# A change to a kernel

A Trainium2 kernel in raw Bass. Each change is traced through the code before it is run; then its result is given, and at the end why.

## The inputs

From the reference program:

~~~python
D_MODEL = 1024
BATCH = 1
SEQ = 1024
DEPTH = 1
N_MEM = 256
HEAD_DIM = 64
MIX_WIDTH = D_MODEL
NSA_HEADS = (MIX_WIDTH // 2) // HEAD_DIM
NSA_KV_GROUPS = 2
NSA_HPG = NSA_HEADS // NSA_KV_GROUPS
NSA_WIDTH = NSA_HEADS * HEAD_DIM
NSA_KV_WIDTH = NSA_KV_GROUPS * HEAD_DIM
CMP_BLOCK = 32
CMP_STRIDE = 16
CMP_HIDDEN = 2 * HEAD_DIM
SEL_BLOCK = 64
SEL_TOPK = 8
WINDOW = 512
Q_BLOCK = 128
RET_HEADS = (MIX_WIDTH - NSA_WIDTH) // HEAD_DIM
RET_WIDTH = RET_HEADS * HEAD_DIM
RET_CHUNK = 128
ROPE_BASE = 10000.0
PROJ_WIDTH = NSA_WIDTH + 6 * NSA_KV_WIDTH + 3 * NSA_HEADS + 4 * RET_WIDTH
PROJ_SPLIT_POINTS = (NSA_WIDTH, NSA_WIDTH + 6 * NSA_KV_WIDTH,
                     NSA_WIDTH + 6 * NSA_KV_WIDTH + 3 * NSA_HEADS)
MEM_HEADS = 4
MEM_WIDTH = MEM_HEADS * HEAD_DIM
N_GROUPS = 4
EXPERTS_PER_GROUP = 8
N_EXPERTS = N_GROUPS * EXPERTS_PER_GROUP
TOP_K_IN_GROUP = 2
EXPERT_FF = D_MODEL // 4
MOE_BLOCK = 128
EPS = 1e-6
NEG_INF = -1e30
FORCE_SCORE = 1e9
~~~

The reference program's inputs, by name, type and shape:

~~~text
x: float32 [1, 1024, 1024]
mem: float32 [1, 256, 1024]
mix_norm: float32 [1, 1024]
w_in: float32 [1, 1024, 3352]
nsa_q_norm: float32 [1, 64]
nsa_kcmp_norm: float32 [1, 64]
nsa_ksel_norm: float32 [1, 64]
nsa_kwin_norm: float32 [1, 64]
cmp_pos_k: float32 [1, 32, 64]
cmp_pos_v: float32 [1, 32, 64]
cmp_k_w1: float32 [1, 2048, 128]
cmp_k_w2: float32 [1, 128, 64]
cmp_v_w1: float32 [1, 2048, 128]
cmp_v_w2: float32 [1, 128, 64]
nsa_out_norm: float32 [1, 512]
ret_out_norm: float32 [1, 512]
w_out: float32 [1, 1024, 1024]
mem_x_norm: float32 [1, 1024]
mem_kv_norm: float32 [1, 1024]
mem_wq: float32 [1, 1024, 256]
mem_wkv: float32 [1, 1024, 512]
mem_q_norm: float32 [1, 64]
mem_k_norm: float32 [1, 64]
mem_wo: float32 [1, 256, 1024]
ffn_norm: float32 [1, 1024]
router_group_w: float32 [1, 1024, 4]
router_group_b: float32 [1, 4]
router_expert_w: float32 [1, 4, 1024, 8]
router_expert_b: float32 [1, 4, 8]
exp_w_gate: float32 [1, 32, 1024, 256]
exp_w_up: float32 [1, 32, 1024, 256]
exp_w_down: float32 [1, 32, 256, 1024]
~~~

## The kernel

This version passes the check below. Parts that the changes do not touch are left out, as marked.

~~~python
from contextlib import ExitStack
import numpy as np
import concourse.bass as bass
from concourse import mybir
F32 = mybir.dt.float32
F32R = mybir.dt.float32r
BF16 = mybir.dt.bfloat16
I32 = mybir.dt.int32
ALU = mybir.AluOpType
ACT = mybir.ActivationFunctionType
AX = mybir.AxisListType
P = 128
D = 1024
S = 1024
KT = D // P
NT = S // P
HD = 64
NH = 8
# ... lines 19 to 23 left out
NC = 64
# ... lines 25 to 34 left out
ROWS_RING = 5
AHEAD = 5
STEPS = 3
# ... lines 38 to 43 left out
EPS = 1e-6
# ... lines 45 to 59 left out
    def __init__(self, eng, sem, base=0):
        self.eng, self.sem, self.base, self.n = eng, sem, base, 0
# ... lines 62 to 73 left out
def bc(ap, shape):
    return ap.to_broadcast(shape)
def heads(ap, n=NH):
    return ap.rearrange("p (h d) -> p h d", h=n)
# ... lines 78 to 80 left out
def phase_project(nc, m, io):
    with ExitStack() as st:
        sem = phase_semaphores(nc, m)
        sb = lambda n, s, d=F32: st.enter_context(nc.sbuf_tensor(n, s, d))
        ps = lambda n: st.enter_context(nc.psum_tensor(n, [P, 512], F32))
        x = sb("x", [P, D])
        junk = sb("junk", [P, D], BF16)
# ... lines 88 to 91 left out
        rq, rk, t1, t2, qn = [sb(n, [P, 512]) for n in "rq rk t1 t2 qn".split()]
# ... lines 93 to 96 left out
        qT = sb("qT", [P, 512])
# ... lines 98 to 103 left out
        stat = sb("stat", [P, 12])
        pw = sb("pw", [P, 12])
# ... lines 106 to 108 left out
        pj = [ps("pj0"), ps("pj1")]
# ... lines 110 to 125 left out
        xv = io["x"].rearrange("(t p) d -> t p d", p=P)
        rv = io["rope"].rearrange("(t p) n -> t p n", p=P)
        ocv = m.oc_d.rearrange("(t p) d -> t p d", p=P)
        with nc.Block() as block:
# ... lines 130 to 243 left out
            def _(pool):
# ... lines 245 to 248 left out
                def root_x(i):
# ... lines 250 to 252 left out
                    nc.gpsimd.tensor_tensor(xr[:], xms[:], m.mhalf[:, 0:1], ALU.pow).then_inc(s["xrs"], 1)
                def split(i):
                    pool.wait_ge(s["evac"], 5 * i + 5)
                    for b, t in enumerate((m.ksT, m.kwT)):
                        nc.gpsimd.tensor_copy(t[:, :, bass.ts(i, P)], kt[:, b]).then_inc(s["split"], 1)
                        pool.wait_ge(s["split"], 4 * i + 2 * b + 1)
                        nc.gpsimd.tensor_tensor(t[HD:P, :, bass.ts(i, P)], kt[HD:P, b], t[HD:P, :, bass.ts(i, P)],
                                                ALU.subtract).then_inc(s["split"], 1)
                        pool.wait_ge(s["split"], 4 * i + 2 * b + 2)
                def body(i, last):
# ... lines 263 to 270 left out
                    nc.gpsimd.tensor_tensor(pw[:], stat[:], m.mhalf[:, 0:12], ALU.pow).then_inc(s["rs"], 1)
# ... lines 272 to 274 left out
                    nc.gpsimd.tensor_tensor(ypw[:], ystat[:, 0:8], m.mhalf[:, 0:8], ALU.pow).then_inc(s["yrs"], 1)
# ... lines 276 to 286 left out
            def _(dve):
# ... lines 288 to 298 left out
                def mean_x(i):
                    dve.wait_ge(s["sq"], i + 1)
                    nc.vector.tensor_scalar(xms[:], ssx[:], 1.0 / D, EPS, ALU.mult, ALU.add).then_inc(s["xms"], 1)
                def body(i, last):
# ... lines 303 to 325 left out
                    nc.vector.tensor_scalar(stat[:], stat[:], 1.0 / HD, EPS, ALU.mult, ALU.add).then_inc(s["ms"], 1)
                    dve.wait_ge(s["rs"], i + 1)
                    nc.vector.tensor_tensor(heads(qn[:]), heads(raw[:, Q, :]),
                                            bc(pw[:, 0:8].unsqueeze(2), [P, NH, HD]), ALU.mult).then_inc(s["qn"], 1)
                    if i:
                        dve.wait_ge(s["split"], 4 * i)
# ... lines 332 to 358 left out
                    nc.vector.tensor_tensor(sg[:], yc[:], t1[:], ALU.mult).then_inc(s["out"], 1)
# ... lines 360 to 449 left out
def phase_keys(nc, m, io):
    T = 2
    with ExitStack() as st:
        sem = phase_semaphores(nc, m)
        sb = lambda n, s, d=F32: st.enter_context(nc.sbuf_tensor(n, s, d))
        ps = lambda n: st.enter_context(nc.psum_tensor(n, [P, 512], F32))
# ... lines 456 to 461 left out
        stat = sb("cstat", [NC, 2])
        pw = sb("cpw", [NC, 2])
# ... lines 464 to 476 left out
        pj = [ps("mpj0"), ps("mpj1")]
        s = {n: sem("k_" + n) for n in (
            "late_in blk hid sig act out ms rs kn cturned chain wkv_in mem_in ssq mms mrs normed turned evac "
            "projected kraw kready cleared").split()}
        with nc.Block() as block:
            @block.sync
            def _(sp):
                sp.dma_start(mem, io["mem"].rearrange("(t p) d -> p t d", p=P)).then_inc(s["mem_in"], 16)
# ... lines 485 to 491 stand in the diff
            def _(act):
                def gates(a):
# ... lines 494 to 511 left out
                for t in range(T):
                    act.wait_ge(s["projected"], t + 1)
                    nc.scalar.activation(kv[:, t], pj[t][:], ACT.Copy).then_inc(s["kraw"], 1)
# ... lines 515 to 530 left out
            def _(pool):
                pool.wait_ge(s["mms"], 1)
                nc.gpsimd.tensor_tensor(mpw[:, 0:T], mstat[:, T:2 * T], m.mhalf[:, 0:T], ALU.pow).then_inc(s["mrs"], 1)
# ... lines 534 to 537 left out
                nc.gpsimd.tensor_tensor(mpw[:], mstat[:], m.mhalf[:, 0:4 * T], ALU.pow).then_inc(s["mrs"], 1)
                pool.wait_ge(s["ms"], 1)
                nc.gpsimd.tensor_tensor(pw[0:NCR], stat[0:NCR], m.mhalf[0:NCR, 0:2], ALU.pow).then_inc(s["rs"], 1)
            @block.vector
            def _(dve):
# ... lines 543 to 576 left out
                dve.wait_ge(s["late_in"], 32)
# ... lines 578 to 585 left out
                nc.vector.tensor_scalar(mstat[:], mstat[:], 1.0 / HD, EPS, ALU.mult, ALU.add).then_inc(s["mms"], 1)
# ... lines 587 to 597 left out
                nc.vector.tensor_scalar(stat[0:NCR], stat[0:NCR], 1.0 / HD, EPS, ALU.mult, ALU.add).then_inc(s["ms"], 1)
# ... lines 599 to 602 left out
                for dup in range(2):
                    nc.vector.tensor_tensor(kn[0:NCR, :, dup, :], kc[0:NCR],
                                            bc(pw[0:NCR].unsqueeze(2), [NCR, NG, HD]), ALU.mult).then_inc(s["kn"], 1)
# ... lines 606 to 660 left out
    eng.dma_start(m.down[slot].rearrange("p (c n) -> p c n", n=RUN),
                  io["w_exp"][e][n:].rearrange("c p n -> p c n")).then_inc(m.down_sem[slot], 16)
# ... lines 663 to 668 stand in the diff
        sb = lambda n, s, d=F32: st.enter_context(nc.sbuf_tensor(n, s, d))
        ps = lambda n: st.enter_context(nc.psum_tensor(n, [P, 512], F32))
        qT = sb("sq", [P, NT, 512])
        sc = [sb(f"ssc{b}", [P, 512]) for b in range(2)]
        pT = [sb(f"spT{b}", [P, 4, P]) for b in range(2)]
        mx, den = [[sb(f"s{n}{b}", [P, NH]) for b in range(2)] for n in ("mx", "den")]
# ... lines 675 to 682 left out
        s = {n: sem("s_" + n) for n in (
            "scored nmax expd probs turned evac outed taken imped impt notsel nturned nevac chain cleared kept").split()}
        qs = [sem(f"s_q{i}") for i in range(NT)]
        first_sel = (8 * 64) // P
        m.first_sel = first_sel
        with nc.Block() as block:
            @block.sync
            def _(sp):
                for i in range(NT):
                    sp.dma_start(qT[:, i, :], m.q_d[i]).then_inc(qs[i], 16)
# ... lines 693 to 698 stand in the diff
                        sp.wait_ge(s["kept"], 16 * i)
                    sp.dma_start(m.oc_d[i * P:(i + 1) * P, 0:512], ocmp[i % 2][:]).then_inc(s["kept"], 16)
                sp.wait_ge(s["kept"], 16 * NT)
            @block.tensor
            def _(pe):
                def scores(i):
                    pe.wait_ge(qs[i], 16)
                    if i >= 2:
                        pe.wait_ge(s["expd"], i - 1)
# ... lines 708 to 755 left out
            def _(act):
                def exponentials(i):
# ... lines 758 to 761 left out
                    for h in range(NH):
                        c = slice(h * NC, (h + 1) * NC)
                        last = nc.scalar.activation(sc[i % 2][:, c], sp_[i % 2][:, c], ACT.Exp, bias=mx[i % 2][:, h:h + 1],
                                                    accum_out=den[i % 2][:, h:h + 1])
                    last.then_inc(s["expd"], 1)
                def unchosen(n):
                    act.wait_ge(s["nturned"], n + 1)
                    nc.scalar.activation(m.notselT[0:NSEL, n], nt[0:NSEL, 0:NG * P].rearrange("p (g q) -> p g q", g=NG),
                                         ACT.Copy).then_inc(s["nevac"], 1)
                act.wait_ge(s["cleared"], 1)
                exponentials(0)
                for i in range(NT):
# ... lines 774 to 778 left out
                    nc.scalar.activation(pT[i % 2][:], tp[i % 2][:].rearrange("p (k q) -> p k q", k=4),
                                         ACT.Copy).then_inc(s["evac"], 1)
                    act.wait_ge(s["outed"], i + 1)
                    if i >= 2:
                        act.wait_ge(s["kept"], 16 * (i - 1))
                    nc.scalar.activation(ocmp[i % 2][:], oc[i % 2][:], ACT.Copy).then_inc(s["taken"], 1)
# ... lines 785 to 788 left out
            def _(dve):
# ... lines 790 to 794 left out
                def finish(i):
                    dve.wait_ge(s["expd"], i + 1)
# ... lines 797 to 802 left out
                    nc.vector.tensor_tensor(b, b, bc(d[:].unsqueeze(2), [P, NH, NC]), ALU.mult).then_inc(s["probs"], 1)
# ... lines 804 to 833 left out
def phase_attend(nc, m, io):
    units = list(attention_units())
    before = list(m.taken)
    with ExitStack() as st:
        sem = phase_semaphores(nc, m)
        sb = lambda n, s, d=F32: st.enter_context(nc.sbuf_tensor(n, s, d))
        qT = sb("aq", [P, 4, 2, P])
        qhi, qlo = [[sb(f"aq{n}{b}", [P, NH, P], F32R) for b in range(2)] for n in ("hi", "lo")]
        ocmp = [sb(f"aoc{b}", [P, 512]) for b in range(2)]
        probs = [sb(f"ap{b}", [P, S]) for b in range(2)]
        pT = [sb(f"apT{b}", [P, NT, P]) for b in range(2)]
# ... lines 845 to 852 stand in the diff
        s = {n: sem("a_" + n) for n in (
            "scored nmax expd turned evac0 evac1 valued read ms rs out oout chain q_in qsplit").split()}
        oc_in = [sem("a_oc0"), sem("a_oc1")]
# ... lines 856 to 860 left out
        ocv = m.oc_d.rearrange("(t p) d -> t p d", p=P)
        U = len(units)
        PER = 2 * NH
        with nc.Block() as block:
            @block.sync
            def _(sp):
                def store(i):
# ... lines 868 to 886 stand in the diff
                    i, h, branch, k0, n = units[u]
                    if u % PER == 0:
                        pe.wait_ge(s["qsplit"], 2 * (i + 1))
                    if u >= 2:
                        pe.wait_ge(s["expd"], u - 1)
# ... lines 892 to 912 left out
                def turn(u):
                    pe.wait_ge(s["expd"], u + 1)
# ... lines 915 to 944 left out
            def evacuate(eng, copy, u, parity, sem_):
# ... lines 946 to 954 left out
            def _(act):
                def softmax(u):
# ... lines 957 to 961 left out
                        act.wait_ge(s["rs"], i - 1)
                    nc.scalar.activation(probs[u % 2][:, 0:n * P], sc[u % 2][:, 0:n * P], ACT.Exp,
# ... lines 964 to 971 stand in the diff
                    if u >= 2:
                        evacuate(act, lambda o, a: nc.scalar.activation(o, a, ACT.Copy), u - 2, 0, s["evac0"])
# ... lines 974 to 980 stand in the diff
                    nc.gpsimd.tensor_copy(qhi[i % 2][:], q).then_inc(s["qsplit"], 1)
# ... lines 982 to 988 stand in the diff
                    nc.gpsimd.tensor_tensor(pw[:], stat[:], m.mhalf[:, 0:8], ALU.pow).then_inc(s["rs"], 1)
            @block.vector
            def _(dve):
                done = Chain(dve, s["chain"])
                def maximum(u):
                    n = units[u][4]
                    dve.wait_ge(s["scored"], u + 1)
                    nc.vector.tensor_reduce(nmax[:, u % 4:u % 4 + 1], sc[u % 2][:, 0:n * P], AX.X, ALU.max,
# ... lines 997 to 1009 left out
                STEPS = 6
                def finish(i, step):
# ... lines 1012 to 1022 left out
                    elif step == 3:
                        done(nc.vector.tensor_tensor(t2[:], t1[:], t1[:], ALU.mult))
                    elif step == 4:
                        done(nc.vector.tensor_reduce(stat[:], heads(t2[:]), AX.X, ALU.add))
                        nc.vector.tensor_scalar(stat[:], stat[:], 1.0 / HD, EPS, ALU.mult,
                                                ALU.add).then_inc(s["ms"], 1)
                    elif step == 5:
                        dve.wait_ge(s["rs"], i + 1)
                        done(nc.vector.tensor_tensor(heads(t1[:]), heads(t1[:]), bc(pw[:].unsqueeze(2), [P, NH, HD]),
                                                     ALU.mult))
# ... lines 1033 to 1044 stand in the diff
                        evacuate(dve, lambda o, a: nc.vector.tensor_copy(o, a), u - 2, 1, s["evac1"])
                    i, since = divmod(u - 2, PER)
                    if i >= 1 and since == 0:
                        gates(i - 1)
                    elif i >= 1 and since <= STEPS:
                        finish(i - 1, since)
AGE = dict(A=0, B=1, C=2, D=3, E=4, F=5)
ORDER = "EFDCBA"
TURNS = dict(A=2, B=2, C=1, D=2, E=1, F=2)
def phase_mix(nc, m, io, out):
    steps = [[(X, st - AGE[X]) for X in ORDER if 0 <= st - AGE[X] < NT] for st in range(NT + 5)]
    use, f = {}, 0
    for step in steps:
        for X, t in step:
            use[X, t] = f
            f += TURNS[X]
# ... lines 1061 to 1069 stand in the diff
        h1, h3, junk = sb("xh1", [P, D]), sb("xh3", [P, D]), sb("xjunk", [P, D], BF16)
        pr = sb("xpr", [P, MH, NMEM])
        big, e8, key, km = [sb("x" + n, [P, c]) for n, c in (("big", NE), ("e8", EG), ("key", EG), ("km", 1))]
        qraw, qn, q2, om = [sb("x" + n, [P, 256]) for n in "qraw qn q2 om".split()]
        turned_to = {X: sb("xT" + X, [P, n, P]) for X, n in dict(A=8, B=8, C=2, D=8, E=2, F=8).items()}
        nm, den, rden, stq, pwq = [sb("x" + n, [P, 4]) for n in "nm den rden stq pwq".split()]
        ssA, msA, rsA, ssE, msE, rsE = [sb("x" + n, [P, 1]) for n in "ssA msA rsA ssE msE rsE".split()]
        sc = ps("xsc", 1024)
        tp = [ps("xtp0"), ps("xtp1")]
        pj = [ps("xpj0"), ps("xpj1")]
# ... lines 1080 to 1114 stand in the diff
                        sp.wait_ge(s["mmE"], 2 * NT)
                        load_expert(sp, m, io, 3 * EG, 3)
                sp.wait_ge(s["h3out"], 16 * NT)
                sp.wait_ge(s["kept"], 16 * NT)
                sp.wait_ge(s["late_in"], 16)
            @block.tensor
            def _(pe):
                def turn(X, t):
                    f = use[X, t]
                    src = dict(A=lambda k: o[t % 2][:, k * P:(k + 1) * P], B=lambda k: h1[:, k * P:(k + 1) * P],
                               C=lambda k: qn[:, k * P:(k + 1) * P],
# ... lines 1126 to 1132 stand in the diff
                    for j in range(TURNS[X]):
                        if f + j >= 2:
# ... lines 1135 to 1144 left out
                def product(X, t):
                    pe.wait_ge(s["evac"], use[X, t] + TURNS[X])
                    if X in "AE":
                        first, second = (t, max(0, t - AGE["E"] + 1)) if X == "A" else (min(NT, t + AGE["E"]), t)
                        if first:
                            pe.wait_ge(s["x1"], 2 * first)
# ... lines 1151 to 1155 left out
                    elif X == "B":
# ... lines 1157 to 1159 left out
                        if f_before:
                            pe.wait_ge(s["lg"], min(NT, f_before))
                        dense(X, t, qb[:, 0:256], lambda k: m.wq[:, k, :], 256, KT)
                    elif X == "F":
# ... lines 1164 to 1166 left out
                        if t:
                            pe.wait_ge(s["lg"], t)
                        dense(X, t, qb[:, 0:36], lambda k: wr[:, k, :], 36, KT)
                    elif X == "C":
                        if t:
                            pe.wait_ge(s["expd"], MH * t)
# ... lines 1173 to 1176 left out
                    elif X == "D":
                        if t:
                            pe.wait_ge(s["om"], t)
# ... lines 1180 to 1194 left out
            def _(act):
                counts = dict(A=(s["mmA"], 2), B=(s["mmB"], 1), C=(s["mmC"], 1), D=(s["mmD"], 1), E=(s["mmE"], 2), F=(s["mmF"], 1))
                def evac(X, t):
# ... lines 1198 to 1201 left out
                    for j in range(TURNS[X]):
                        act.wait_ge(s["turned"], f + j + 1)
                        k = 4 if TURNS[X] == 2 else 2
                        nc.scalar.activation(turned_to[X][:, 4 * j:4 * j + k, :],
                                             tp[(f + j) % 2][:, 0:k * P].rearrange("p (k q) -> p k q", k=k), ACT.Copy,
                                             scale=m.mqgain[:] if X == "C" else 1.0).then_inc(s["evac"], 1)
# ... lines 1208 to 1217 stand in the diff
                    elif X == "C":
                        act.wait_ge(s["nmax"], t + 1)
                        for h in range(MH):
                            nc.scalar.activation(pr[:, h, :], sc[:, h * NMEM:(h + 1) * NMEM], ACT.Exp,
                                                 bias=nm[:, h:h + 1], accum_out=den[:, h:h + 1]).then_inc(s["expd"], 1)
# ... lines 1223 to 1225 left out
                for st, step in enumerate(steps):
# ... lines 1227 to 1237 left out
                    for X in "CB":
                        if X in todo:
# ... lines 1240 to 1245 stand in the diff
                            ms, rs, a, b, n = dict(A=(s["msA"], s["rsA"], msA, rsA, 1), B=(s["msB"], s["rsB"], stq, pwq, 4),
                                                   E=(s["msE"], s["rsE"], msE, rsE, 1))[X]
                            pool.wait_ge(ms, t + 1)
                            nc.gpsimd.tensor_tensor(b[:], a[:], m.mhalf[:, 0:n], ALU.pow).then_inc(rs, 1)
            @block.vector
            def _(dve):
                done = Chain(dve, s["chain"])
                def residual(t, mm, mark):
# ... lines 1254 to 1260 stand in the diff
                    done(nc.vector.scalar_tensor_tensor(k, src, mx, m.c("pref8")[:, 0:n], ALU.is_equal, ALU.mult))
                    done(nc.vector.tensor_reduce(km[:], k, AX.X, ALU.max))
                    done(nc.vector.tensor_scalar(out, k, km[:], None, ALU.is_equal))
                def choose(t):
                    dve.wait_ge(s["lg"], t + 1)
                    if t == 0:
                        dve.wait_ge(s["late_in"], 16)
                    G, E = m.lg[:, t, 0:4], m.lg[:, t, 4:36].rearrange("p (g e) -> p e g", g=4)
                    hottest(G, m.gmax[:, t:t + 1], 4, key[:, 0:4], m.ghot[:, t, :])
                    done(nc.vector.tensor_tensor(big[:].rearrange("p (g e) -> p e g", g=4), E,
                                                 bc(m.ghot[:, t, :].unsqueeze(1), [P, EG, 4]), ALU.mult))
                    done(nc.vector.tensor_reduce(e8[:], big[:].rearrange("p (g e) -> p e g", g=4), AX.X, ALU.add))
                    hottest(e8[:], m.top[:, 0, t:t + 1], EG, key[:], m.ehot[:, 0, t, :])
                    done(nc.vector.scalar_tensor_tensor(e8[:], m.ehot[:, 0, t, :], TAKEN, e8[:], ALU.mult, ALU.add))
# ... lines 1275 to 1281 stand in the diff
                        dve.wait_ge(s["w_in"], 64)
# ... lines 1283 to 1289 stand in the diff
                        done(nc.vector.tensor_tensor(q2[:], qraw[:], qraw[:], ALU.mult))
                        done(nc.vector.tensor_reduce(stq[:], heads(q2[:], MH), AX.X, ALU.add))
                        nc.vector.tensor_scalar(stq[:], stq[:], 1.0 / HD, EPS, ALU.mult, ALU.add).then_inc(s["msB"], 1)
# ... lines 1293 to 1295 left out
                        nc.vector.tensor_tensor(heads(qn[:], MH), heads(qraw[:], MH),
                                                bc(pwq[:].unsqueeze(2), [P, MH, HD]), ALU.mult).then_inc(s["qn"], 1)
                    elif X == "C":
                        dve.wait_ge(s["mmC"], t + 1)
                        if t:
                            dve.wait_ge(s["expd"], MH * t)
                        nc.vector.tensor_reduce(nm[:], heads(sc[:], MH), AX.X, ALU.max, negate=True
                                ).then_inc(s["nmax"], 1)
                    elif X == "D":
# ... lines 1305 to 1307 left out
                        nc.vector.tensor_tensor(heads(om[:], MH), heads(ov[:, 0:256], MH),
                                                bc(rden[:].unsqueeze(2), [P, MH, HD]), ALU.mult).then_inc(s["om"], 1)
                    elif X == "E":
                        residual(t, s["mmE"], s["x2"])
                        dve.wait_ge(s["sqE"], t + 1)
                        nc.vector.tensor_scalar(msE[:], ssE[:], 1.0 / D, EPS, ALU.mult, ALU.add).then_inc(s["msE"], 1)
                        dve.wait_ge(s["w_in"], 64)
                        dve.wait_ge(s["rsE"], t + 1)
                        if t:
# ... lines 1317 to 1327 stand in the diff
                            dve.wait_ge(s["expd"], MH * (t + 1))
                            done(nc.vector.reciprocal(rden[:], den[:]))
                    todo = dict(step)
# ... lines 1331 to 1337 left out
def phase_route(nc, m, io):
    with ExitStack() as st:
        sem = phase_semaphores(nc, m)
        sb = lambda n, s, d=F32: st.enter_context(nc.sbuf_tensor(n, s, d))
        ps = lambda n, w=512: st.enter_context(nc.psum_tensor(n, [P, w], F32))
# ... lines 1343 to 1359 left out
        s = {n: sem("r_" + n) for n in "gs d both counted placed rhot hit ihot mapped keyed ranked laned picked named chain".split()}
        PART = NT // 2
        flat = lambda t: t[:].rearrange("p k t -> p (k t)")
        with nc.Block() as block:
# ... lines 1364 to 1390 left out
                nc.tensor.matmul(pp[:, 0:256], m.c("before"), rows, start=True, stop=False)
# ... lines 1392 to 1412 left out
            def _(dve):
# ... lines 1414 to 1422 left out
                tt(gs[:], m.lg[:, :, 0:4], bc(m.gmax[:].unsqueeze(2), [P, NT, 4]), ALU.subtract).then_inc(s["gs"], 1)
# ... lines 1424 to 1489 left out
                tt(hits[:], bc(m.c("item").unsqueeze(1), [P, 2 * NT, MAXI]),
                   bc(flat(item).unsqueeze(2), [P, 2 * NT, MAXI]), ALU.is_equal).then_inc(s["hit"], 1)
                for b in range(2 * NT // PART):
                    c = slice(b * PART, (b + 1) * PART)
                    tt(rhot[:, c], bc(m.c("iota").unsqueeze(1), [P, PART, P]),
                       bc(flat(row)[:, c].unsqueeze(2), [P, PART, P]), ALU.is_equal).then_inc(s["rhot"], 1)
# ... lines 1496 to 1508 left out
def phase_experts(nc, m, io, out):
    with ExitStack() as st:
        sem = phase_semaphores(nc, m)
        sb = lambda n, s, d=F32: st.enter_context(nc.sbuf_tensor(n, s, d))
        ps = lambda n, w=512: st.enter_context(nc.psum_tensor(n, [P, w], F32))
        idx, to = [[sb(f"e{n}{j}", [P, 1], I32) for j in range(k)] for n, k in (("idx", ROWS_RING), ("to", STEPS))]
        mark, omark, ymark, bmark, zero, idle = [
            sb(n, [P, 1], I32) for n in "emark eomark eymark ebmark ezero eidle".split()]
        xg, y = m.xg, m.y
# ... lines 1518 to 1533 left out
        s = {n: sem("e_" + n) for n in (
            "idx turned xT0 xT1 gated silu h hturned hT down y mark omark ymark bmark chain whot weighed cleared to "
            "listed").split()}
        got = [sem(f"e_got{k}") for k in range(ROWS_RING)]
        kept, back = [[sem(f"e_{n}{j}") for j in range(STEPS)] for n in ("kept", "back")]
# ... lines 1539 to 1581 left out
        with nc.Block() as block:
            @block.sync
            def _(sp):
# ... lines 1585 to 1587 left out
                def load(wait, n, experts, part):
                    chosen = [(slot, expert(at)) for slot, at in experts]
                    sp.wait_ge(s[wait], n)
                    for slot, e in chosen:
                        part(sp, m, io, e, slot)
# ... lines 1593 to 1613 left out
            def _(pool):
# ... lines 1615 to 1625 left out
                    nc.gpsimd.tensor_tensor(mark[:], idx[k][:], idx[k][:], ALU.add).then_inc(s["mark"], 1)
# ... lines 1627 to 1630 left out
                def bring(b, j, other=None):
# ... lines 1632 to 1634 left out
                    elif j >= STEPS:
                        pool.wait_ge(kept[k], 16 * (used(b, j) - 1))
                    if other is not None:
                        pool.wait_ge(kept[(k + 1) % STEPS], other)
# ... lines 1639 to 1641 left out
                    nc.gpsimd.tensor_copy(to[k][:], row_of(b, j)).then_inc(s["to"], 1)
                    pool.wait_ge(s["to"], n + 1)
                    nc.gpsimd.tensor_tensor(bmark[:], to[k][:], to[k][:], ALU.add).then_inc(s["bmark"], 1)
                    nc.gpsimd.indirect_dma_start(y[k][:], None, rows_out, bass.IndirectOffsetOnAxis(to[k][:], 0),
                                                 bounds_check=S - 1, oob_is_err=False).then_inc(back[k], 16)
                def add(b, j):
# ... lines 1648 to 1653 left out
                    nc.gpsimd.indirect_dma_start(rows_out, bass.IndirectOffsetOnAxis(to[k][:], 0), y[k][:], None,
                                                 bounds_check=S - 1, oob_is_err=False).then_inc(kept[k], 16)
# ... lines 1656 to 1689 left out
                for j in range(STEPS):
                    at = place(0, j, ROWS_RING)
                    pool.wait_ge(got[at], 16 * (last + turn(0, j, ROWS_RING) + (1 if j == 0 else 0)))
                    pool.wait_ge(kept[j], 16 * (last + used(0, j)))
                for k in range(ROWS_RING):
                    if k not in [place(0, j, ROWS_RING) for j in range(STEPS)]:
                        pool.wait_ge(got[k], 16 * len(range(k, FIXED, ROWS_RING)))
            @block.tensor
            def _(pe):
                def turn_x(b, j):
                    k = place(b, j, ROWS_RING)
                    pe.wait_ge(got[k], 16 * turn(b, j, ROWS_RING))
# ... lines 1702 to 1857 left out
def build(nc, io, out):
    with ExitStack() as st:
        sb = lambda n, s, d=F32: st.enter_context(nc.sbuf_tensor(n, s, d))
        sem = lambda n: st.enter_context(nc.semaphore(n))
        m = Memory()
        dram = lambda n, s: nc.dram_tensor(n, s, F32, kind="Internal").ap()
        m.q_d = dram("q_d", [NT, P, 512])
        m.oc_d = dram("oc_d", [S, D])
# ... lines 1866 to 1871 stand in the diff
        m.kmT, m.vm = sb("kmT", [P, 2, 2, NMEM]), sb("vm", [P, 2, 256])
        m.w1_in, m.w2_in = [sem("w1_k_in"), sem("w1_v_in")], sem("w2_in")
        m.w_out_in = sem("w_out_in")
        m.w_sem, m.down_sem = [[sem(f"{n}_sem{k}") for k in range(RING)] for n in ("w", "down")]
# ... lines 1876 to 1884 left out
        m.gateup = [slot(k)[:, 0:KT * 2 * FF] for k in range(SLOTS)]
        m.down = [slot(k)[:, KT * 2 * FF:W] for k in range(SLOTS)]
        upper = m.arena[:, 2 * W:4 * W]
        m.tail = m.arena[:, 4 * W:]
        m.w1 = m.arena[:, KT * (PROJ - 1024):KT * (PROJ - 1024) + CB * P].rearrange("p (a n) -> p a n", a=2)
        m.w_out = upper[:, 0:KT * D].rearrange("p (k n) -> p k n", k=KT)
        m.wq = upper[:, KT * D:KT * D + KT * 256].rearrange("p (k n) -> p k n", k=KT)
# ... lines 1892 to 1905 stand in the diff
            m.kcT, m.vc = ab("kcT", [P, NG, 2, NC]), ab("vc", [P, NG, 2, HD])
            phase_keys(nc, m, io)
            m.notselT = ab("notselT", [P, NT // 2, NG, P], BF16)
            phase_select(nc, m, io)
            phase_attend(nc, m, io)
        m.late = sb("late", [P, NLATE])
        m.lg = sb("lg", [P, NT, 36])
# ... lines 1913 to 1919 stand in the diff
        m.gexp, m.dexp = sb("gexp", [P, NT, 4]), sb("dexp", [P, NT])
        m.pair, m.pairs, m.nth, m.second, m.side, m.ovend = [
            sb("r" + n, [P, NE]) for n in "pair pairs nth second side ovend".split()]
# ... lines 1923 to 1925 left out
        m.rows = sb("rows", [P, 4 + STEPS * (TURNS_MAX + 1)], I32)
        phase_route(nc, m, io)
        phase_experts(nc, m, io, out)
def early_tables():
# ... lines 1930 to 1934 left out
    lg = np.log1p(-2.0 ** (-5.0 - np.arange(NH)))
# ... lines 1936 to 1987 left out
def rope_tables():
    half = HD // 2
    inv = 10000.0 ** (-np.arange(half, dtype=np.float32) / half)
    ang = (np.arange(S, dtype=np.float32)[:, None] * inv[None, :].astype(np.float32)).astype(np.float64)
    lg = np.log1p(-2.0 ** (-5.0 - np.arange(NH)))
# ... lines 1993 to 1996 left out
def kernel(**inputs):
# ... lines 1998 to 2030 left out
    io = {n: nc.dram_tensor("in_" + n, v.shape, mybir.dt.from_np(v.dtype), kind="ExternalInput").ap()
# ... lines 2032 to 2036 left out
~~~

## The check

Each version is built for the chip and then run in the instruction-level simulator with its race detector on. The run must end, and the outputs must be finite and agree with the reference within bounds. A version can fail by a data race, a semaphore race, a deadlock, NaN or inf, wrong values, a read of memory that it has not written, or a refusal by the build. The simulator fills memory that was never written with NaN and refuses most reads of bytes that still belong to an earlier tile.

## Change 1, to the kernel above

~~~diff
--- before.py
+++ after.py
@@ -485,7 +485,7 @@
                 sp.dma_start(gmem[:], io["g_memkv"]).then_inc(s["mem_in"], 16)
                 sp.dma_start(wkv, io["mem_wkv"].rearrange("(k p) n -> p k n", p=P)).then_inc(s["wkv_in"], 16)
                 sp.dma_start(m.middle[:], io["middle"]).then_inc(s["late_in"], 16)
-                sp.dma_start(m.gout[:], io["g_out"][:, 0:512]).then_inc(s["late_in"], 16)
+                sp.dma_start(m.gout, io["g_out"][:, 0:512]).then_inc(s["late_in"], 16)
                 for e in range(2):
                     load_expert(sp, m, io, e * EG, e)
             @block.scalar
@@ -663,6 +663,12 @@
 def load_expert(eng, m, io, e, slot):
     load_gateup(eng, m, io, e, slot)
     load_down(eng, m, io, e, slot)
+def load_q(sp, m, q, i, landed):
+    for parity in range(2):
+        for half in range(2):
+            sp.dma_start(q[HD * half:HD * half + HD, :, parity, :],
+                         m.q_d[i, HD * parity:HD * parity + HD, :].rearrange("p (a q) -> p a q", a=4)
+                         ).then_inc(landed, 16)
 def phase_select(nc, m, io):
     with ExitStack() as st:
         sem = phase_semaphores(nc, m)
@@ -693,6 +699,7 @@
                 sp.dma_start(m.w_out, io["w_out"].rearrange("(k p) n -> p k n", p=P)).then_inc(m.w_out_in, 16)
                 sp.dma_start(m.wq, io["mem_wq"].rearrange("(k p) n -> p k n", p=P)).then_inc(m.w_out_in, 16)
                 sp.dma_start(m.wo, io["mem_wo"].rearrange("(k p) n -> p k n", p=P)).then_inc(m.w_out_in, 16)
+                load_q(sp, m, m.first[:, 0, :].rearrange("p (a b q) -> p a b q", a=4, b=2), 0, m.q0_in)
                 for i in range(NT):
                     sp.wait_ge(s["taken"], i + 1)
                     if i:
@@ -845,8 +852,9 @@
         nmax = sb("anm", [P, 4])
         den = [sb(f"aden{b}", [P, 2 * NH]) for b in range(2)]
         w = [sb(f"aw{b}", [P, 3 * NH]) for b in range(2)]
+        q0 = m.first[:, 0, :].rearrange("p (n q) -> p n q", n=NH)
         t1, t2, out = [m.tail[:, k * 512:(k + 1) * 512] for k in range(3)]
-        stat, pw = sb("astat", [P, 8]), sb("apw", [P, 8])
+        stat, pw = m.laststat, m.lastpw
         sc = [st.enter_context(nc.psum_tensor(f"asc{b}", [P, S], F32)) for b in range(2)]
         tp = [st.enter_context(nc.psum_tensor(f"atp{b}", [P, 512], F32)) for b in range(2)]
         ov = [st.enter_context(nc.psum_tensor(f"aov{b}", [P, 512], F32)) for b in range(2)]
@@ -868,19 +876,19 @@
                     sp.wait_ge(s["out"], i + 1)
                     sp.dma_start(ocv[i, :, 0:512], out[:]).then_inc(s["oout"], 16)
                 for i in range(NT):
+                    if i >= 2:
+                        sp.wait_ge(s["qsplit"], 2 * i)
                     if i:
-                        sp.wait_ge(s["qsplit"], 2 * i)
-                    for parity in range(2):
-                        for half in range(2):
-                            sp.dma_start(qT[HD * half:HD * half + HD, :, parity, :],
-                                         m.q_d[i, HD * parity:HD * parity + HD, :].rearrange("p (a q) -> p a q", a=4)
-                                         ).then_inc(s["q_in"], 16)
+                        load_q(sp, m, qT, i, s["q_in"])
                     if i >= 2:
                         store(i - 2)
                     sp.dma_start(ocmp[i % 2][:], ocv[i, :, 0:512]).then_inc(oc_in[i % 2], 16)
+                sp.wait_ge(s["oout"], 16)
+                sp.wait_ge(s["qsplit"], 2)
+                sp.dma_start(m.first[:, 0, :], ocv[0]).then_inc(m.first_in, 16)
+                sp.dma_start(m.first[:, 1, :], io["x"][0:P, :]).then_inc(m.first_in, 16)
                 store(NT - 2)
-                store(NT - 1)
-                sp.wait_ge(s["oout"], 16 * NT)
+                sp.wait_ge(s["oout"], 16 * (NT - 1))
             @block.tensor
             def _(pe):
                 def scores(u):
@@ -964,8 +972,8 @@
                                          bias=nmax[:, u % 4:u % 4 + 1],
                                          accum_out=den[i % 2][:, branch * NH + h:branch * NH + h + 1]
                                                  ).then_inc(s["expd"], 1)
-                act.wait_ge(s["q_in"], 64)
-                nc.scalar.activation(qhi[0][:], qT[:].rearrange("p a b q -> p (a b) q"), ACT.Copy).then_inc(s["qsplit"], 1)
+                act.wait_ge(m.q0_in, 64)
+                nc.scalar.activation(qhi[0][:], q0, ACT.Copy).then_inc(s["qsplit"], 1)
                 for u in range(U + 2):
                     if u < U:
                         softmax(u)
@@ -974,7 +982,8 @@
             @block.gpsimd
             def _(pool):
                 def split(i):
-                    pool.wait_ge(s["q_in"], 64 * (i + 1))
+                    pool.wait_ge(s["q_in"], 64 * i)
+                    pool.wait_ge(s["qsplit"], 2 * i)
                     if i >= 2:
                         pool.wait_ge(s["scored"], PER * (i - 1))
                     q = qT[:].rearrange("p a b q -> p (a b) q")
@@ -982,7 +991,7 @@
                     pool.wait_ge(s["qsplit"], 2 * i + 1)
                     nc.gpsimd.tensor_tensor(qlo[i % 2][:], q, qhi[i % 2][:], ALU.subtract).then_inc(s["qsplit"], 1)
                 split(1)
-                for i in range(NT):
+                for i in range(NT - 1):
                     if i + 2 < NT:
                         split(i + 2)
                     pool.wait_ge(s["ms"], i + 1)
@@ -1033,12 +1042,12 @@
                     else:
                         if i:
                             dve.wait_ge(s["oout"], 16 * i)
-                        nc.vector.tensor_tensor(out[:], t1[:], m.gout[:], ALU.mult).then_inc(s["out"], 1)
+                        nc.vector.tensor_tensor(out[:], t1[:], m.gout, ALU.mult).then_inc(s["out"], 1)
                         dve.wait_ge(s["out"], i + 1)
                 dve.wait_ge(s["qsplit"], 1)
-                nc.vector.tensor_tensor(qlo[0][:], qT[:].rearrange("p a b q -> p (a b) q"), qhi[0][:],
+                nc.vector.tensor_tensor(qlo[0][:], q0, qhi[0][:],
                                         ALU.subtract).then_inc(s["qsplit"], 1)
-                for u in range(U + 3 + STEPS):
+                for u in range(U + 5):
                     if u < U:
                         maximum(u)
                     if 2 <= u < U + 2:
@@ -1061,9 +1070,11 @@
     with ExitStack() as st:
         sem = phase_semaphores(nc, m)
         sb = lambda n, s, d=F32: st.enter_context(nc.sbuf_tensor(n, s, d))
-        m.x1 = sb("x1", [P, NT, D])
+        others = sb("x1", [P, NT - 1, D])
+        x1 = lambda t: others[:, t - 1, :] if t else m.first[:, 1, :]
         ps = lambda n, w=512: st.enter_context(nc.psum_tensor(n, [P, w], F32))
-        o = [sb(f"xo{b}", [P, D]) for b in range(2)]
+        o = [m.first[:, 0, :], sb("xo1", [P, D])[:]]
+        t1, t2, out7 = [m.tail[:, k * 512:(k + 1) * 512] for k in range(3)]
         gx, gf = sb("xgx", [P, D]), sb("xgf", [P, D])
         wr = sb("xwr", [P, KT, 36])
         br = sb("xbr", [P, 36])
@@ -1080,35 +1091,41 @@
         qb, ov = ps("xqb"), ps("xov")
         s = {n: sem("x_" + n) for n in (
             "w_in turned evac mmA mmB mmC mmD mmE mmF x1 x2 sqA sqE msA msE msB rsA rsE rsB h1 h3 h3out qraw qn nmax "
-            "expd om lg chain late_in kept").split()}
+            "expd om lg chain late_in kept ms7 rs7 o7 o7out").split()}
         av = out.rearrange("b (t p) d -> (b t) p d", p=P)
         o_in = [sem("x_o0"), sem("x_o1")]
         ocv = m.oc_d.rearrange("(t p) d -> t p d", p=P)
         xv = io["x"].rearrange("(t p) d -> t p d", p=P)
         hv = m.h_d.rearrange("(t p) d -> t p d", p=P)
+        def loaded(t):
+            return (o_in[t % 2], 32 * ((t + 1) // 2)) if t else (m.first_in, 32)
         with nc.Block() as block:
             @block.sync
             def _(sp):
                 def load(t):
                     if t >= 2:
                         sp.wait_ge(s["turned"], use["A", t - 2] + 2)
-                    sp.dma_start(o[t % 2][:], ocv[t]).then_inc(o_in[t % 2], 16)
-                    sp.dma_start(m.x1[:, t, :], xv[t]).then_inc(o_in[t % 2], 16)
-                load(0)
+                    sp.dma_start(o[t % 2], ocv[t]).then_inc(o_in[t % 2], 16)
+                    sp.dma_start(x1(t), xv[t]).then_inc(o_in[t % 2], 16)
+                load(1)
                 sp.dma_start(gx[:], io["g_memx"]).then_inc(s["w_in"], 16)
                 sp.dma_start(gf[:], io["g_ffn"]).then_inc(s["w_in"], 16)
                 sp.dma_start(wr[:], io["w_router"].rearrange("(p k) e -> p k e", p=P)).then_inc(s["w_in"], 16)
                 sp.dma_start(br[:], io["b_router"]).then_inc(s["w_in"], 16)
                 sp.dma_start(m.late[:], io["late"]).then_inc(s["late_in"], 16)
+                sp.wait_ge(s["o7"], 1)
+                sp.dma_start(ocv[NT - 1, :, 0:512], out7).then_inc(s["o7out"], 16)
                 for step in range(1, len(steps)):
-                    if step < NT:
+                    if step == NT - 1:
+                        sp.wait_ge(s["o7out"], 16)
+                    if 1 < step < NT:
                         load(step)
                     t = step - AGE["E"]
                     if 0 <= t < NT:
                         sp.wait_ge(s["h3"], t + 1)
                         sp.dma_start(hv[t], h3[:]).then_inc(s["h3out"], 16)
                         sp.wait_ge(s["x2"], 2 * t + 2)
-                        sp.dma_start(av[t], m.x1[:, t, :]).then_inc(s["kept"], 16)
+                        sp.dma_start(av[t], x1(t)).then_inc(s["kept"], 16)
                     if step == NT - 1 + AGE["E"]:
                         sp.wait_ge(s["mmA"], 2 * NT)
                         load_expert(sp, m, io, 2 * EG, 2)
@@ -1126,7 +1143,7 @@
                                D=lambda k: pr[:].rearrange("p h c -> p (h c)")[:, k * P:(k + 1) * P],
                                E=lambda k: om[:, k * P:(k + 1) * P], F=lambda k: h3[:, k * P:(k + 1) * P])[X]
                     if X == "A":
-                        pe.wait_ge(o_in[t % 2], 32 * (t // 2 + 1))
+                        pe.wait_ge(*loaded(t))
                     else:
                         ready, n = dict(B=(s["h1"], 1), C=(s["qn"], 1), D=(s["expd"], MH), E=(s["om"], 1), F=(s["h3"], 1))[X]
                         pe.wait_ge(ready, n * (t + 1))
@@ -1208,10 +1225,10 @@
                 def work(X, t):
                     if X == "A":
                         act.wait_ge(s["x1"], 2 * t + 2)
-                        nc.scalar.activation(junk[:], m.x1[:, t, :], ACT.Square, accum_out=ssA[:]).then_inc(s["sqA"], 1)
+                        nc.scalar.activation(junk[:], x1(t), ACT.Square, accum_out=ssA[:]).then_inc(s["sqA"], 1)
                     elif X == "E":
                         act.wait_ge(s["x2"], 2 * t + 2)
-                        nc.scalar.activation(junk[:], m.x1[:, t, :], ACT.Square, accum_out=ssE[:]).then_inc(s["sqE"], 1)
+                        nc.scalar.activation(junk[:], x1(t), ACT.Square, accum_out=ssE[:]).then_inc(s["sqE"], 1)
                     elif X == "B":
                         act.wait_ge(s["mmB"], t + 1)
                         nc.scalar.activation(qraw[:], qb[:, 0:256], ACT.Copy).then_inc(s["qraw"], 1)
@@ -1240,6 +1257,8 @@
                             work(X, todo[X])
             @block.gpsimd
             def _(pool):
+                pool.wait_ge(s["ms7"], 1)
+                nc.gpsimd.tensor_tensor(m.lastpw[:], m.laststat[:], m.mhalf[:, 0:8], ALU.pow).then_inc(s["rs7"], 1)
                 for step in steps:
                     for X, t in step:
                         if X in "ABE":
@@ -1254,7 +1273,7 @@
                     for half in range(2):
                         c = slice(512 * half, 512 * half + 512)
                         dve.wait_ge(mm, 2 * t + half + 1)
-                        nc.vector.tensor_tensor(m.x1[:, t, c], m.x1[:, t, c], pj[half][:], ALU.add).then_inc(mark, 1)
+                        nc.vector.tensor_tensor(x1(t)[:, c], x1(t)[:, c], pj[half][:], ALU.add).then_inc(mark, 1)
                         dve.wait_ge(mark, 2 * t + half + 1)
                 def hottest(src, mx, n, k, out):
                     done(nc.vector.tensor_reduce(mx, src, AX.X, ALU.max))
@@ -1275,7 +1294,7 @@
                     hottest(e8[:], m.top[:, 1, t:t + 1], EG, key[:], m.ehot[:, 1, t, :])
                 def work(X, t):
                     if X == "A":
-                        dve.wait_ge(o_in[t % 2], 32 * (t // 2 + 1))
+                        dve.wait_ge(*loaded(t))
                         residual(t, s["mmA"], s["x1"])
                         dve.wait_ge(s["sqA"], t + 1)
                         nc.vector.tensor_scalar(msA[:], ssA[:], 1.0 / D, EPS, ALU.mult, ALU.add).then_inc(s["msA"], 1)
@@ -1283,7 +1302,7 @@
                         dve.wait_ge(s["rsA"], t + 1)
                         if t:
                             dve.wait_ge(s["turned"], use["B", t - 1] + 2)
-                        nc.vector.scalar_tensor_tensor(h1[:], m.x1[:, t, :], rsA[:], gx[:], ALU.mult,
+                        nc.vector.scalar_tensor_tensor(h1[:], x1(t), rsA[:], gx[:], ALU.mult,
                                                        ALU.mult).then_inc(s["h1"], 1)
                     elif X == "B":
                         dve.wait_ge(s["qraw"], t + 1)
@@ -1317,11 +1336,17 @@
                             dve.wait_ge(s["turned"], use["F", t - 1] + 2)
                             dve.wait_ge(s["h3out"], 16 * t)
                         v = lambda a: a.rearrange("p (q k) -> p q k", k=KT)
-                        nc.vector.scalar_tensor_tensor(h3[:].rearrange("p (k q) -> p q k", k=KT), v(m.x1[:, t, :]),
+                        nc.vector.scalar_tensor_tensor(h3[:].rearrange("p (k q) -> p q k", k=KT), v(x1(t)),
                                                        rsE[:], v(gf[:]), ALU.mult, ALU.mult).then_inc(s["h3"], 1)
                     elif X == "F":
                         dve.wait_ge(s["mmF"], t + 1)
                         nc.vector.tensor_tensor(m.lg[:, t, :], qb[:, 0:36], br[:], ALU.add).then_inc(s["lg"], 1)
+                done(nc.vector.tensor_tensor(t2, t1, t1, ALU.mult))
+                done(nc.vector.tensor_reduce(m.laststat[:], heads(t2), AX.X, ALU.add))
+                nc.vector.tensor_scalar(m.laststat[:], m.laststat[:], 1.0 / HD, EPS, ALU.mult, ALU.add).then_inc(s["ms7"], 1)
+                dve.wait_ge(s["rs7"], 1)
+                done(nc.vector.tensor_tensor(heads(t1), heads(t1), bc(m.lastpw[:].unsqueeze(2), [P, NH, HD]), ALU.mult))
+                nc.vector.tensor_tensor(out7, t1, m.gout, ALU.mult).then_inc(s["o7"], 1)
                 for step in steps:
                     for X, t in step:
                         if X == "D":
@@ -1866,6 +1891,9 @@
         m.h_d = dram("h_d", [S, D])
         m.arena = sb("arena", [P, KT * PROJ])
         m.early = sb("early", [P, NEARLY])
+        m.first = sb("first", [P, 2, S])
+        m.laststat, m.lastpw = sb("laststat", [P, 8]), sb("lastpw", [P, 8])
+        m.q0_in, m.first_in = sem("q0_in"), sem("first_in")
         m.gcol = sb("gcol", [P, 8])
         m.mhalf = sb("mhalf", [P, 16])
         m.qgain, m.mqgain = sb("qgain", [P, 1]), sb("mqgain", [P, 1])
@@ -1892,14 +1920,14 @@
         m.wo = upper[:, KT * D + KT * 256:KT * D + KT * 256 + 2 * D].rearrange("p (k n) -> p k n", k=2)
         with ExitStack() as st2:
             ab = lambda n, s, d=F32: st2.enter_context(nc.sbuf_tensor(n, s, d))
-            m.kcvcT = ab("kcvcT", [P, 2, S])
+            m.kcvcT = m.first
             m.ksT, m.kwT = ab("ksT", [P, NG, S], F32R), ab("kwT", [P, NG, S], F32R)
             m.vs, m.vw = ab("vs", [P, S]), ab("vw", [P, S])
             m.gate = ab("gate", [P, NT * 24])
             m.w2, m.pos = ab("cw2", [P, 2, HD]), ab("cpos", [P, 2, CB])
             phase_project(nc, m, io)
             m.middle = ab("middle", [P, NMIDDLE])
-            m.gout = ab("gout", [P, 512])
+            m.gout = m.tail[:, 1536:2048]
             m.identb, m.causalb, m.windowb = [ab(n, [P, P], BF16) for n in "identb causalb windowb".split()]
             m.eselb = ab("eselb", [P, S], BF16)
             m.cbiasb = ab("cbiasb", [P, NT * NC], BF16)
@@ -1913,7 +1941,8 @@
         m.gmax, m.ghot, m.top = sb("gmax", [P, NT]), sb("ghot", [P, NT, 4]), sb("top", [P, 2, NT])
         m.ehot = sb("ehot", [P, 2, NT, EG])
         phase_mix(nc, m, io, out)
-        m.xg, m.y = [[sb(f"e{n}{j}", [P, D]) for j in range(k)] for n, k in (("xg", ROWS_RING), ("y", STEPS))]
+        m.xg = [sb(f"exg{j}", [P, D]) for j in range(ROWS_RING)]
+        m.y = [m.first[:, 0, :], m.first[:, 1, :], sb("ey2", [P, D])[:]]
         m.spare = sb("wdn5", [P, W - GATEUP])[:]
         m.gateup += [sb(f"wgu{k}", [P, GATEUP])[:] for k in range(SLOTS, RING)]
         m.down += [m.tail[:, 0:W - GATEUP], m.spare]
~~~

### Trace

1. Hunks in order.
- Keys SP: destination `m.gout` is now an AP.
- New `load_q`: four DMAs, +64 on the given semaphore.
- Select SP: q tile 0 goes to `m.first[:, 0, :]` on `m.q0_in`.
- Attend head: `q0` view; `stat, pw` become `m.laststat, m.lastpw`.
- Attend SP: q loads start at i=1; `m.first` gets oc tile 0 and x tile 0 on `m.first_in`; store(7) is removed.
- Attend ACT, Pool, DVE: sources, `q_in` counts, Pool trips 8 to 7, DVE trips U+9 to U+5.
- Mix: `x1(t)`, `o`, `loaded(t)`, tail views, semaphores ms7, rs7, o7, o7out; the end of finish(7) is moved here.
- Build: `first`, `laststat`, `lastpw`, two semaphores, `kcvcT` and `gout` aliases; experts' y[0], y[1] alias `first`.

2. Shapes. `first` is [128, 2, 1024], the shape `kcvcT` had. `m.first[:, 0, :]` has 1024 columns, split as a=4, b=2, q=128. `load_q` writes 64 partitions × 4 × 128 per DMA, and all four (half, parity) pairs cover the tile. `q0` as (n q) with n=8 has the same order as "(a b) q". Partitions come from dim 0 only, as the Trainium skill's SBUF page requires.

3. Does the select load overwrite `kcvcT` while it is needed? Projected k/v feed the compression in keys. The write falls in a later Block than keys. The printed select lines show no `kcvcT` reader. The scope of `first` is the whole build, so no stale tile is involved.

4. Attend q counts. ACT waits `m.q0_in` 64, which is all four DMAs; qsplit becomes 1. DVE waits 1 and makes it 2. SP issues `load_q` for i=1 with no wait, and `qT` has no earlier user. Pool `split(1)` waits q_in 64 and qsplit 2, then makes 3 and 4. SP i=2 waits qsplit 4, so `qT` is free and q_in's earlier 64 has fully landed; Pool waits 128. At i=7 SP waits 14, and Pool waits 448 and 14. PE's `2 * (i + 1)` is unchanged. The new qsplit wait in Pool keeps its increments behind those of ACT and DVE: no mixed meeting.

5. Refill of `m.first[:, 0, :]` in attend. Its q0 readers are ACT's copy and DVE's subtract, both completed at qsplit 2, which SP waits for. The DRAM source `ocv[0]` needs store(0): `sp.wait_ge(s["oout"], 16)`. Can another store supply that 16? DVE waits `16 * i` before it writes `out` again, and store(i) waits out i+1, so stores do not overlap; the count is unambiguous. Columns 512 onward come from project, whose final waits are left out; select already works in a later Block. `m.first[:, 1, :]` is the idle second half of `kcvcT`.

6. End of attend. After i=7 stores 0..5 are issued; store(6) follows, and the final wait is 16*7=112. That matches seven stores. The last `ocmp` load is used by finish(7).

7. DVE loop split. With PER=16 and eight tiles U=128. u-2 now ends at 130: divmod gives (8,0), (8,1), (8,2), which are gates(7), finish(7,1), finish(7,2). The old end, u-2=134, gave since=6. Steps 3, 4, 5 and the else are missing. Mix issues the square, reduce and scale, then the pow multiply, then the multiply by `m.gout`: exactly those four. The last evacuation needs u=U+1=129, still covered. Steps 1 and 2 are left out, but printed step 3 starts from `t1`, the buffer mix also takes. Does removing the eighth Pool pow starve ACT's `rs` wait? Its largest value is 7-1=6, and Pool gives 7.

8. Mix prologue. DVE: t2 from t1, chained; reduce to laststat, chained; in-place scale increments ms7. Pool's first instructions wait ms7 and do the pow into lastpw, then rs7. DVE waits rs7, multiplies t1 and chains it, then writes out7 and increments o7. Each read-after-write has a semaphore, which the Trainium skill's vector page demands even on one engine. `out7` equals attend's `out`, last read by store(6), which was waited for at 112. `mhalf` has 16 columns and 8 are used.

9. Can SP block at `wait_ge(s["o7"], 1)`? The DVE and Pool prologue needs nothing from this SP stream. load(1) and the weights are issued ahead of the wait. No cycle.

10. Loads. load(1) comes before the loop; step 1 loads nothing; steps 2..7 load 2..7. Step 7 first waits o7out 16, so `ocv[7]` is complete before its read. `loaded`: t=1 gives o_in[1] 32, t=2 gives o_in[0] 32*(3//2)=32, t=3 gives 64, t=6 gives 32*(7//2)=96, t=7 gives 128. Even tiles now have only 2, 4, 6 on o_in[0], so 96 is the total. t=0 uses first_in 32, both DMAs. Two loads on one semaphore never overlap: load(4) waits for the turn of A,2, and PE needed the full 32 for it. load(2) overwrites `first[:, 0, :]` after turned of A,0, the only reader of o[0].

11. `x1(t)`: t=1..7 map to others 0..6, t=0 to `first[:, 1, :]`. The residual's read and write, ACT's squares, h1, h3 and the av store all use it. `o[t % 2][:, ...]` in the turn works on an AP. The old `m.x1` was scoped to mix, so no later phase could rely on it.

12. Experts. y[0] was last read by PE for tile 6. y[1] was last read by the av[0] store, covered by `kept` 16*NT. `[:]` on a 2-D AP is already used (`t1[:]` of a tail slice). The indirect DMA sees [128, 1024] with contiguous rows, with partitions still in dim 0.

13. `gout` in the arena. PROJ=512+768+24+2048=3352, and KT*PROJ=26816. W=4096+2048=6144, so tail is 24576..26816, 2240 wide. gout takes 26112..26624; t1, t2 and out7 end at 26112. In keys, expert slots 0 and 1 cover 0..12288 and w1 covers 18624..22720. Select's w_out, wq and wo end at 24576. Mix's slots 2 and 3 also end there. The tail becomes a `down` slot only after mix. Do `mem` (2048 columns) and `wkv` (4096) sit in the tail during keys? Their definitions are left out; together they fit in 12288..18432. No printed line puts them in the tail, so the point stays unproven rather than found.

14. Space. `first` replaces `kcvcT`, then x1's first tile and xo0, then two y tiles: 8 KiB each time. The two 32-byte tiles are the only lasting growth; route carries 8 KiB more but its total cannot be formed. Six more semaphores are requested; the reuse code is left out.

15. Weighing. No printed line shows a fault. The riskiest access is the refill of `m.first[:, 0, :]` from `ocv[0]` in attend, closed by the waits on oout 16 and qsplit 2. The split finish matches step for step. What remains is the unseen placement of `mem` and `wkv` against `gout`. The forecast is a pass.

Verdict before the run: it passes the check (chance of passing: 80 in 100).

### Result

The version passed the check.

## Why change 1 passed

A near version failed with a semaphore race:

~~~text
SemaphoreRace: Pool (I-6117) increments semaphore 229:a_qsplit from 2 to 3 and is not ordered after DVE (I-6167)'s wait for it >= 1, which can be met by Activation (I-5432) (incremented it to 1) and also by this update: on hardware the wait may pass after either.
~~~

From that version to this one:

~~~diff
--- before.py
+++ after.py
@@ -984,4 +984,5 @@
                 def split(i):
                     pool.wait_ge(s["q_in"], 64 * i)
+                    pool.wait_ge(s["qsplit"], 2 * i)
                     if i >= 2:
                         pool.wait_ge(s["scored"], PER * (i - 1))
~~~

The likeliest break is the shared counter `a_qsplit`. Tile 0 is now loaded in the select phase, so `load_q` for tile 1 starts with no wait on `qsplit`, and `q_in` reaches 64 independently of tile 0's split.

In the near version Pool's `split(1)` waited only for `q_in` 64. Its copy to `qhi[1]` could then increment `qsplit` before Activation's copy to `qhi[0]` did. DVE's `dve.wait_ge(s["qsplit"], 1)` could be met by either, which is the pair in the message: Activation's increment to 1, or Pool's, seen going from 2 to 3.

The added `pool.wait_ge(s["qsplit"], 2 * i)` holds Pool at 2 for i=1. The second increment comes from DVE's subtract, issued after DVE's own wait on 1. Pool's increment is therefore ordered behind that wait.

The kernel before the change had this order indirectly. Pool waited for `q_in` 128, and SP issued the second load only after `sp.wait_ge(s["qsplit"], 2 * i)`, that is, 2.

The rule, from the message: an increment that could also meet a wait must be ordered after it, or after the increments that the wait counted. On a chip, a wait met by Pool's increment would let DVE read `qhi[0]` before it is written (not run).

The trace in hindsight. The forecast was right. Step 4 decided it: "The new qsplit wait in Pool keeps its increments behind those of ACT and DVE". It names the added wait, the values 2, 3 and 4, and the reason. One clause is false: step 14 says that "route carries 8 KiB more". `m.xg` and `m.y` are allocated before `phase_route(nc, m, io)` is called, so the two y tiles that `first` replaces were already held during route, and `first` adds nothing there. The forecast did not rest on it.

The pass settles step 13's open question about `mem` and `wkv` against `gout` for the simulated run, and step 14's space and semaphore totals for the build. Step 13 rested on left-out definitions, step 3 on unseen select lines, step 5 on project's unseen final waits, and step 7 on unseen finish steps 1 and 2.

To carry over. When a load loses its wait on a shared counter, check whether that wait also ordered another engine's increments of the counter; if so, that order has to be kept some other way, as here by Pool's own wait.
